# A change to a kernel

A Trainium2 kernel in Tile for eight cores. Each change is traced through the code before it is run; then its result is given, and at the end why.

## The inputs

From the reference program:

~~~python
D_MODEL = 1024
BATCH = 1
SEQ = 1024
DEPTH = 1
HEAD_DIM = 64
FOX_HEADS = 8
DIL_GROUPS = ((128, 1), (512, 4), (2048, 16))
DIL_HEADS_PER_GROUP = 4
DIL_HEADS = DIL_HEADS_PER_GROUP * len(DIL_GROUPS)
D_FF = 4 * D_MODEL
ROPE_THETA = 500000.0
ROPE_DIM = HEAD_DIM // 4
Q_BLOCK = 128
EPS = 1e-6
NEG_INF = -1e30
FOX_W = FOX_HEADS * HEAD_DIM
DIL_W = DIL_HEADS * HEAD_DIM
DIL_OUT_W = DIL_HEADS_PER_GROUP * HEAD_DIM
IN_SPLIT_SIZES = (FOX_W, FOX_W, FOX_W, FOX_HEADS, DIL_W, DIL_W, DIL_W, D_MODEL, D_MODEL)
D_IN = sum(IN_SPLIT_SIZES)
kernel_name = 'hybrid_fox_dilated_gated_block'
_drawn_inputs = setup_float32
def setup_float32(seed: int = 0) -> dict:
    key = jax.random.key(0)
    ks = jax.random.split(key, 12)
    f32 = jnp.float32
    def nrm(k, shape, fan_in):
        return jax.random.normal(k, shape, f32) * (fan_in ** -0.5)
    return {
        'x': jax.random.normal(ks[0], (BATCH, SEQ, D_MODEL), f32),
        'norm_attn_g': 1.0 + 0.02 * jax.random.normal(ks[1], (DEPTH, D_MODEL), f32),
        'w_in': nrm(ks[2], (DEPTH, D_MODEL, D_IN), D_MODEL),
        'b_forget': 2.0 + 0.5 * jax.random.normal(ks[3], (DEPTH, FOX_HEADS), f32),
        'w_branch_a': nrm(ks[4], (DEPTH, FOX_W, D_MODEL), FOX_W),
        'w_branch_b': nrm(ks[5], (DEPTH, DIL_OUT_W, D_MODEL), DIL_OUT_W),
        'w_out': nrm(ks[6], (DEPTH, D_MODEL, D_MODEL), D_MODEL),
        'norm_mlp_g': 1.0 + 0.02 * jax.random.normal(ks[7], (DEPTH, D_MODEL), f32),
        'w_up': nrm(ks[8], (DEPTH, D_MODEL, D_FF), D_MODEL),
        'w_down': nrm(ks[9], (DEPTH, D_FF, D_MODEL), D_FF),
        'norm_final_g': 1.0 + 0.02 * jax.random.normal(ks[10], (D_MODEL,), f32),
    }
def setup_float32(seed=0):
    import zlib
    import numpy as np
    out = dict(_drawn_inputs(seed))
    spreads = {}
    factors = {'norm_attn_g': 6.822, 'norm_mlp_g': 8.932, 'norm_final_g': 8.483}
    for name, (base, spread) in spreads.items():
        noise = np.random.default_rng([zlib.crc32(name.encode()), seed]).standard_normal(out[name].shape)
        drawn = base * np.exp(spread * noise) if base else spread * noise
        out[name] = __import__('jax').numpy.asarray(drawn.astype(out[name].dtype))
    for name, factor in factors.items():
        out[name] = (out[name] * factor).astype(out[name].dtype)
    return out
def setup_inputs():
    return {k: jnp.asarray(v).astype(jnp.bfloat16) for k, v in setup_float32(0).items()}
~~~

## The kernel

This version passes the check below.

~~~python
import numpy as np
import concourse.bass as bass
from concourse import mybir
F32 = mybir.dt.float32
BF16 = mybir.dt.bfloat16
F16 = mybir.dt.float16
ACT = mybir.ActivationFunctionType
ALU = mybir.AluOpType
AX = mybir.AxisListType
NEG = -1.0e30
EPS = 1e-6
NW = 15
GROUPS = [list(range(8))]
def input_shard_spec():
    return {}
def _np_bf16():
    import ml_dtypes
    return ml_dtypes.bfloat16
def _tables():
    i = np.arange(128)
    tau = np.where(i < 64, 2 * i, 2 * (i - 64) + 1)
    m = np.arange(128)
    out = {}
    out["ident"] = np.eye(128)
    ok = tau[None, :] <= tau[:, None]
    out["fS"] = np.where(ok, 0, NEG)
    out["fT"] = np.where(ok.T, 0, NEG)
    d = m[:, None] - m[None, :]
    g2 = [np.where((d % 8 == 0) & (d + 128 * j >= 0), 0, NEG) for j in (3, 2, 1, 0)]
    g1 = [np.where((d % 2 == 0) & (d + 128 * j >= 0) & (d + 128 * j <= 256), 0, NEG) for j in (0, 1, 2)]
    MS, MT = [], []
    for p in range(2):
        g0 = {}
        for e in (-1, 0, 1):
            diff = (2 * m + p)[:, None] - (128 * e + tau)[None, :]
            g0[e] = np.where((diff >= 0) & (diff <= 128), 0, NEG)
        blocks = g2 + [g0[0], g0[1], g1[0], g1[1], g0[-1], g1[2]]
        MS.append(np.concatenate(blocks, 1))
        MT.append(np.concatenate([b.T for b in blocks], 1))
    out["MS"] = np.stack(MS)
    out["MT"] = np.stack(MT)
    inv = np.power(np.float32(500000.0), -np.arange(8, dtype=np.float32) * 2.0 / 16)
    def cs(t):
        a = (t.astype(np.float32)[..., None] * inv).astype(np.float32)
        c, s_ = np.cos(a), np.sin(a)
        return np.concatenate([c, c, s_, s_], -1).astype(np.float32)
    ropeA = cs(128 * np.arange(8)[None, :] + tau[:, None]).reshape(128, 256)
    ropeB = np.stack([cs(2 * (128 * np.arange(4)[None, :] + m[:, None]) + p).reshape(128, 128) for p in range(2)])
    tri = (tau[:, None] <= tau[None, :]).astype(np.float32)
    return out, np.concatenate([tri, np.ones((128, 128), np.float32), ropeA], 1), ropeB
def kernel(tc, ins, outs):
    nc = tc.nc
    x = ins["x"]
    w_in = ins["w_in"][0].rearrange("(k p) c -> p k c", p=128)
    wa_d = ins["w_branch_a"][0].rearrange("(k p) c -> p k c", p=128)
    wb_d = ins["w_branch_b"][0].rearrange("(k p) c -> p k c", p=128)
    wo_d = ins["w_out"][0].rearrange("(k p) c -> p k c", p=128)
    wu_d = ins["w_up"][0].rearrange("(k p) c -> p k c", p=128)
    wd_d = ins["w_down"][0].rearrange("(k p) c -> p k c", p=128)
    out = outs[0]
    bf = _np_bf16()
    tabs, tri_np, ropeB_np = _tables()
    inl = {k: nc.inline_tensor(np.ascontiguousarray(v.astype(bf)), name="tb_" + k) for k, v in tabs.items()}
    qk_np = np.zeros((64, 5632), np.float16)
    qk_np[1:4, 0:1024] = 64.0
    qk_np[0, 2048:4096] = 64.0
    inl_qk = nc.inline_tensor(qk_np, name="tb_qk")
    inl_tri = nc.inline_tensor(np.ascontiguousarray(tri_np.astype(np.float32)), name="tb_tri")
    inl_rb = nc.inline_tensor(np.ascontiguousarray(ropeB_np), name="tb_ropeb")
    from contextlib import ExitStack
    st = ExitStack()
    with st:
        cst = st.enter_context(tc.sbuf_pool(name="cst", bufs=1))
        wk = st.enter_context(tc.sbuf_pool(name="wk", bufs=1))
        w8 = st.enter_context(tc.sbuf_pool(name="w8", bufs=NW))
        ps = st.enter_context(tc.psum_pool(name="ps", bufs=2))
        BUFS = {"s": 3, "t": 2, "v": 1, "m": 1, "g": 1}
        def P(tag, name, shape=(128, 512), dt=F32):
            return ps.tile(list(shape), dt, name=name, tag=tag, bufs=BUFS[tag])
        def slot(name, shape, dt=BF16):
            return w8.tile(list(shape), dt, name=name, tag="w")
        ld = nc.sync.dma_start
        st.enter_context(tc.manual_schedule())
        chain = []
        def after(ins, name):
            tc.add_manual_dep(ins.ins, name, mybir.DependencyInfo(mybir.DependencyClass.Sync, mybir.DependencyReason.DATA),
                              reason="pace")
        def bulk(out_, in_, gate=None):
            n = out_.shape[1] // 2
            for h in range(2):
                d = ld(out=out_[:, h * n:(h + 1) * n, :], in_=in_[:, h * n:(h + 1) * n, :])
                if len(chain) >= 2:
                    after(d, chain[-2].ins.name)
                if gate is not None:
                    after(d, gate.ins.name)
                chain.append(d)
        xt = []
        def load_x(R, n=1):
            xv = x[0, R * 128:(R + n) * 128, :].rearrange("(r i w) d -> w i r d", w=2, i=64)
            for w in range(2):
                ld(out=xs_[R // 4][w * 64:(w + 1) * 64, R % 4:R % 4 + n, :], in_=xv[w])
            for q in range(R, R + n):
                xt.append(xs_[q // 4][:, q % 4, :])
        nc.scalar.preload_act_table_set("natural_log_exp_and_others")
        xs_ = [slot("xA", [128, 4, 1024]), slot("xB", [128, 4, 1024])]
        load_x(0)
        ident = cst.tile([128, 128], BF16, name="ident")
        ld(out=ident[:], in_=inl["ident"][:, :])
        g1v = cst.tile([128, 8], BF16, name="g1v")
        ld(out=g1v[:], in_=ins["norm_attn_g"][0].rearrange("(k p) -> p k", p=128))
        load_x(1)
        load_x(2, 2)
        pid = nc.sync.partition_id()
        par = pid % 2
        hj = pid // 2
        f64 = pid * 64
        j64 = hj * 64
        QB, KB, VB = 1544, 2312, 3080
        GA = 3848
        WA = slot("WA", [128, 8, 336])
        WB = slot("WB", [128, 8, 448])
        def lw(t, c, off, n=64):
            ld(out=t[:, :, c:c + n], in_=w_in[:, :, bass.ds(off, n)], allow_slow_non_contiguous=True)
        lw(WA, 0, j64 + VB)
        lw(WA, 64, f64 + 1024)
        lw(WA, 128, j64 + KB)
        lw(WA, 192, pid + 1536, 1)
        bfor = cst.tile([128, 1], BF16, name="bfor")
        ld(out=bfor[:], in_=ins["b_forget"][0:1, bass.ds(pid, 1)].to_broadcast([128, 1]))
        load_x(4, 2)
        load_x(6, 2)
        lw(WA, 208, f64)
        lw(WA, 272, f64 + 512)
        hTa = slot("hTa", [128, 4, 1024], F16)
        hTb = slot("hTb", [128, 4, 1024], F16)
        hown = slot("hown", [128, 8, 512], F16)
        def hk(k):
            return (hTa if k < 4 else hTb)[:, k % 4, :]
        idh = cst.tile([128, 128], F16, name="idh")
        nc.vector.tensor_copy(idh[:], ident[:])
        nhalf = cst.tile([128, 1], F32, name="nhalf")
        nc.vector.memset(nhalf[:], -0.5)
        QK = cst.tile([128, 5632], F16, name="QK")
        qf, kf, k0 = QK[:, 0:1024], QK[:, 1024:2048], QK[:, 2048:3072]
        k1, k2 = QK[:, 3072:3584], QK[:, 3584:4096]
        qD = QK[:, 4096:5632].rearrange("p (g c) -> p g c", g=3)
        aA = cst.tile([128, 8, 216], F16, name="aA")
        aB = cst.tile([128, 4, 450], F16, name="aB")
        F4 = cst.tile([128, 8, 4], F16, name="F4")
        xrA = wk.tile([128, 8, 65], F32, name="xrA")
        xrB = wk.tile([128, 4, 5, 16], F32, name="xrB")
        zf = wk.tile([128, 8], F32, name="zf")
        one8 = wk.tile([128, 8], F32, name="one8")
        G = nc.gpsimd
        def memsets():
            G.memset(aA[:].rearrange("p r (a c) -> p r a c", a=3)[:, :, 0:2, 64:65], 1.0)
            G.memset(aB[:, :, 384:385], 1.0)
            G.memset(aB[:, :, 449:450], 1.0)
            G.memset(F4[:, :, 0:1], 64.0)
            G.memset(one8[:], 1.0)
        wd = []
        def load_wd(i, gate=None):
            n_, c = i // 4, i % 4
            t = slot("wd%d" % i, [128, 8, 512])
            bulk(t[:], wd_d[:, c * 8:(c + 1) * 8, n_ * 512:(n_ + 1) * 512], gate)
            wd.append(t)
        dgs = {}
        def stats(R):
            ss = wk.tile([128, 1], F32, name="ss", tag="ss", bufs=4)
            junk = wk.tile([128, 1024], BF16, name="junk", tag="junk", bufs=2)
            nc.scalar.activation(junk[:], xt[R], ACT.Square, accum_out=ss[:])
            rr = wk.tile([128, 1], F32, name="rs", tag="rs", bufs=4)
            G.tensor_scalar(ss[:], ss[:], 1.0 / 1024, EPS, ALU.mult, ALU.add)
            G.tensor_tensor(rr[:], ss[:], nhalf[:], ALU.pow)
            dgs[R] = rr
        def diag(R):
            dg = wk.tile([128, 128], F16, name="dg", tag="dg", bufs=3)
            nc.vector.tensor_scalar(dg[:], ident[:], dgs[R][:], None, ALU.mult)
            dgs[R] = dg
        def flip(R):
            t, dg = xt[R], dgs[R]
            pa, pb = P("s", "pxa", (128, 4, 128)), P("s", "pxb", (128, 4, 128))
            for k in range(8):
                nc.tensor.matmul((pa if k < 4 else pb)[:, k % 4, :], t[:, k * 128:(k + 1) * 128], dg[:], start=True, stop=True)
            cols = slice(R * 128, (R + 1) * 128)
            nc.vector.tensor_tensor(hTa[:, :, cols], pa[:], g1v[:, 0:4].unsqueeze(2).to_broadcast([128, 4, 128]), ALU.mult)
            nc.vector.tensor_tensor(hTb[:, :, cols], pb[:], g1v[:, 4:8].unsqueeze(2).to_broadcast([128, 4, 128]), ALU.mult)
        def owncopy(R):
            G.tensor_copy(hown[:, 0:4, R * 64:(R + 1) * 64], hTa[:, :, bass.ds(pv * 64 + R * 128, 64)])
            G.tensor_copy(hown[:, 4:8, R * 64:(R + 1) * 64], hTb[:, :, bass.ds(pv * 64 + R * 128, 64)])
        def projA(R):
            pA = P("t", "pA")
            for k in range(8):
                nc.tensor.matmul(pA[:, 0:193], hk(k)[:, R * 128:(R + 1) * 128], WA[:, k, 0:193], start=(k == 0), stop=(k == 7))
            nc.scalar.copy(aA[:, R, :].rearrange("p (a c) -> p a c", a=3)[:, :, 0:64], pA[:, 0:192].rearrange("p (a c) -> p a c", a=3))
            nc.scalar.copy(xrA[:, R, :], pA[:, 128:193])
        def projQK(h):
            pq = P("s", "pq")
            for k in range(8):
                nc.tensor.matmul(pq[:], WA[:, k, 208:336], hk(k)[:, h * 512:(h + 1) * 512], start=(k == 0), stop=(k == 7))
            nc.scalar.mul(qf[0:64, h * 512:(h + 1) * 512], pq[0:64, :], 0.125)
            nc.vector.tensor_copy(kf[0:64, h * 512:(h + 1) * 512], pq[64:128, :])
        for i, o_ in enumerate((QB, QB + 256, QB + 512, KB + 256, KB + 512, VB + 256, VB + 512)):
            lw(WB, i * 64, j64 + o_)
        pv = nc.gpsimd.partition_id() % 2
        ld(out=QK[64:128, :], in_=inl_qk[:, :])
        rB = cst.tile([128, 4, 32], F32, name="rB")
        ld(out=rB[:].rearrange("p a b -> p (a b)"), in_=inl_rb[bass.ds(par, 1), :, :].rearrange("o p c -> (o p) c"))
        tri = cst.tile([128, 512], F32, name="tri")
        ld(out=tri[:], in_=inl_tri[:, :])
        def rope(xr, cos, sin, o1, o2, shp, nm, lo, hi):
            A_ = wk.tile(shp, F32, name="rpA" + nm)
            B_ = wk.tile(shp, F32, name="rpB" + nm)
            G.tensor_tensor(A_[:], xr, cos, ALU.mult)
            G.tensor_tensor(B_[:], xr, sin, ALU.mult)
            G.tensor_tensor(o1, lo(A_), hi(B_), ALU.subtract)
            G.tensor_tensor(o2, hi(A_), lo(B_), ALU.add)
        def projB(b):
            pB = [None]
            def part(k0_, k1_):
                if k0_ == 0:
                    pB[0] = P("s", "pB")
                for k in range(k0_, k1_):
                    nc.tensor.matmul(pB[0][:, 0:448], hown[:, k, b * 128:(b + 1) * 128], WB[:, k, :], start=(k == 0), stop=(k == 7))
                if k1_ == 8:
                    nc.scalar.copy(aB[:, b, 0:384], pB[0][:, 0:384])
                    nc.scalar.copy(aB[:, b, 385:449], pB[0][:, 384:448])
                    nc.scalar.copy(xrB[:, b], pB[0][:, 0:320].rearrange("p (h d) -> p h d", d=64)[:, :, 0:16])
                    qk = aB[:, b, 0:320].rearrange("p (h d) -> p h d", d=64)
                    rope(xrB[:, b], rB[:, b, 0:16].unsqueeze(1).to_broadcast([128, 5, 16]),
                         rB[:, b, 16:32].unsqueeze(1).to_broadcast([128, 5, 16]),
                         qk[:, :, 0:8], qk[:, :, 8:16], [128, 5, 16], "b", lambda t: t[:, :, 0:8], lambda t: t[:, :, 8:16])
            return [lambda: part(0, 4), lambda: part(4, 8)]
        fillB = [projB(b) for b in range(4)]
        wz = wk.tile([128, 512], BF16, name="wz")
        nc.vector.memset(wz[:], 0.0)
        for i in range(8):
            pz = P("t", "pz")
            nc.tensor.matmul(pz[:], wz[:, 0:128], wz[:], start=True, stop=True)
        stats(0)
        stats(1)
        memsets()
        diag(0)
        flip(0)
        stats(2)
        diag(1)
        flip(1)
        diag(2)
        for R in range(7):
            if R + 3 < 8:
                stats(R + 3)
            if R + 2 < 8:
                flip(R + 2)
            projA(R)
            if R + 3 < 8:
                diag(R + 3)
            owncopy(R)
            if R == 4:
                projQK(0)
            if R >= 5:
                for f in fillB[R - 5]:
                    f()
        owncopy(7)
        fS = cst.tile([128, 128], BF16, name="fS")
        fT = cst.tile([128, 128], BF16, name="fT")
        ld(out=fS[:], in_=inl["fS"][:, :])
        ld(out=fT[:], in_=inl["fT"][:, :])
        MS = cst.tile([128, 1280], BF16, name="MS")
        MT = cst.tile([128, 1280], BF16, name="MT")
        ld(out=MS[:], in_=inl["MS"][bass.ds(par, 1), :, :].rearrange("o p c -> (o p) c"))
        ld(out=MT[:], in_=inl["MT"][bass.ds(par, 1), :, :].rearrange("o p c -> (o p) c"))
        wgb = slot("wgb", [128, 4096])
        wg = wgb[:, 0:2048].rearrange("p (k c) -> p k c", c=256)
        wb = wgb[:, 2048:4096].rearrange("p (k c) -> p k c", c=1024)
        for i in range(2):
            ld(out=wg[:, :, i * 128:(i + 1) * 128], in_=w_in[:, :, bass.ds(pid * 128 + (GA + i * 1024), 128)])
        xo = cst.tile([128, 1024], BF16, name="xo")
        xv = x[0, bass.ds(pid * 128, 128), :].rearrange("(i w) d -> w i d", w=2)
        for w in range(2):
            ld(out=xo[w * 64:(w + 1) * 64, :], in_=xv[w])
        wa = slot("wa", [128, 4, 1024])
        bulk(wa[:], wa_d)
        bulk(wb, wb_d)
        wo = []
        for n_ in range(2):
            t = slot("wo%d" % n_, [128, 8, 512])
            bulk(t[:], wo_d[:, :, n_ * 512:(n_ + 1) * 512])
            wo.append(t)
        g2v = cst.tile([128, 8], BF16, name="g2v")
        ld(out=g2v[:], in_=ins["norm_mlp_g"][0].rearrange("(k p) -> p k", p=128))
        gfv = cst.tile([128, 1024], BF16, name="gfv")
        ld(out=gfv[:], in_=ins["norm_final_g"][:].unsqueeze(0).to_broadcast([128, 1024]))
        wu = []
        def load_wu(c, gate=None):
            t = slot("wu%d" % c, [128, 8, 512])
            bulk(t[:], wu_d[:, :, c * 512:(c + 1) * 512], gate)
            wu.append(t)
        for c in range(4):
            load_wu(c)
        projA(7)
        rA = tri[:, 256:512].rearrange("p (r c) -> p r c", c=32)
        rope(xrA[:, :, 0:16], rA[:, :, 0:16], rA[:, :, 16:32], aA[:, :, 144:152], aA[:, :, 152:160], [128, 8, 16], "a",
             lambda t: t[:, :, 0:8], lambda t: t[:, :, 8:16])
        az = wk.tile([128, 8], F32, name="az")
        nc.vector.tensor_scalar(zf[:].unsqueeze(2), xrA[:, :, 64:65], bfor[:], None, ALU.add)
        nc.vector.tensor_scalar(az[:], zf[:], -1.0, None, ALU.mult)
        nc.vector.tensor_tensor(az[:], az[:], zf[:], ALU.min)
        nc.scalar.activation(az[:], az[:], ACT.Exp)
        nc.scalar.activation(az[:], az[:], ACT.Ln, bias=1.0)
        nc.scalar.preload_act_table_set("exp_and_others")
        lf = wk.tile([128, 8], F32, name="lf")
        nc.vector.scalar_tensor_tensor(lf[:], zf[:], 0.0, az[:], ALU.min, ALU.subtract)
        cs = wk.tile([128, 8], F32, name="cs")
        nc.vector.tensor_tensor_scan(cs[:], one8[:], lf[:], 0.0, ALU.mult, ALU.add)
        nc.vector.tensor_tensor(cs[:], cs[:], lf[:], ALU.subtract)
        for f in fillB[2]:
            f()
        projQK(1)
        load_wu(4)
        load_wu(5)
        pF = P("m", "pF")
        nc.tensor.matmul(pF[:, 0:8], tri[:, 0:128], lf[:], start=True, stop=False)
        nc.tensor.matmul(pF[:, 0:8], tri[:, 128:256], cs[:], start=False, stop=True)
        nF = wk.tile([128, 8], F32, name="nF")
        nc.vector.tensor_scalar(nF[:], pF[:, 0:8], -1.0 / 64, None, ALU.mult)
        for i in range(3):
            nc.vector.tensor_copy(F4[:, :, 1 + i], nF[:])
            if i < 2:
                nc.vector.tensor_tensor(nF[:], nF[:], F4[:, :, 1 + i], ALU.subtract)
        for f in fillB[3]:
            f()
        fill = []
        gS = cst.tile([128, 8, 256], F16, name="gS")
        def gates(a, h):
            pg = [None]
            def part(k0_, k1_):
                if k0_ == 0:
                    pg[0] = P("s" if a == 0 else "g", "pg")
                for k in range(k0_, k1_):
                    nc.tensor.matmul(pg[0][:], wg[:, k, a * 128:(a + 1) * 128], hk(k)[:, h * 512:(h + 1) * 512], start=(k == 0), stop=(k == 7))
                if k1_ == 8:
                    nc.scalar.activation(gS[:, h * 4:h * 4 + 4, a * 128:(a + 1) * 128], pg[0][:].rearrange("p (s t) -> p s t", s=4), ACT.Tanh, scale=0.5)
            return [lambda: part(0, 4), lambda: part(4, 8)]
        for a in range(2):
            for h in range(2):
                fill += gates(a, h)
        def run_fill(n):
            for _ in range(min(n, len(fill))):
                fill.pop(0)()
        run_fill(4)
        for h in range(2):
            pr = P("t", "pr")
            for b in range(4):
                nc.tensor.matmul(pr[64:68, b * 128:(b + 1) * 128], F4[:, h * 4 + b, :], idh[:], start=True, stop=True)
            (nc.scalar.copy if h else nc.vector.tensor_copy)(kf[64:68, h * 512:(h + 1) * 512], pr[64:68, :])
        def trK0():
            pt0 = P("v", "pt0", (128, 1024), F16)
            for R in range(8):
                nc.tensor.transpose(pt0[0:64, R * 128:(R + 1) * 128], aA[:, R, 144:208], idh[:])
            nc.scalar.copy(k0[0:64, :], pt0[0:64, :])
        def trB1():
            pt1 = P("v", "pt1", (128, 1024), F16)
            pt3 = P("m", "pt3", (128, 1024), F16)
            for b in range(4):
                nc.tensor.transpose(pt1[:, b * 128:(b + 1) * 128], aB[:, b, 0:128], idh[:])
                nc.tensor.transpose(pt3[:, b * 128:(b + 1) * 128], aB[:, b, 128:256], idh[:])
            nc.scalar.mul(qD[0:64, 0, :], pt1[0:64, 0:512], 0.125)
            nc.scalar.mul(qD[0:64, 1, :], pt1[64:128, 0:512], 0.125)
            nc.vector.tensor_scalar(qD[0:64, 2, :], pt3[0:64, 0:512], 0.125, None, ALU.mult)
            nc.vector.tensor_copy(k1[0:64, :], pt3[64:128, 0:512])
        def trB2():
            pt2 = P("v", "pt2", (128, 1024), F16)
            for b in range(4):
                nc.tensor.transpose(pt2[0:64, b * 128:(b + 1) * 128], aB[:, b, 256:320], idh[:])
            nc.vector.tensor_copy(k2[0:64, :], pt2[0:64, 0:512])
        po_cur = {}
        oF = cst.tile([64, 1024], BF16, name="oF")
        oD = cst.tile([64, 512], BF16, name="oD")
        def put_mrow(mx, q_ap, ncol):
            negm = wk.tile([128, 1], F16, name="negm", tag="negm", bufs=4)
            if ncol == 1:
                nc.vector.tensor_scalar(negm[:], mx[:, 0:1], -1.0 / 64, None, ALU.mult)
            elif ncol == 2:
                nc.vector.tensor_scalar(negm[:], mx[:, 0:1], mx[:, 1:2], -1.0 / 64, ALU.max, ALU.mult)
            else:
                nc.vector.tensor_scalar(mx[:, 0:1], mx[:, 0:1], mx[:, 1:2], None, ALU.max)
                nc.vector.tensor_scalar(negm[:], mx[:, 0:1], mx[:, 2:3], -1.0 / 64, ALU.max, ALU.mult)
            return negm
        class Fox:
            def __init__(self, b):
                self.b = b
            def s(self):
                b = self.b
                n = 128 * (b + 1)
                mx = wk.tile([128, 4], F32, name="mx", tag="mx", bufs=4)
                nb_ = 0
                for c0 in range(0, n, 512):
                    w_ = min(512, n - c0)
                    t = P("s", "sf")
                    last = c0 + w_ == n
                    nc.tensor.matmul(t[:, 0:w_], qf[:, b * 128:(b + 1) * 128], kf[:, c0:c0 + w_], start=True, stop=not last)
                    if last:
                        nc.tensor.matmul(t[:, w_ - 128:w_], ident[:], fS[:], start=False, stop=True)
                    nc.vector.reduce_max(mx[:, nb_:nb_ + 1], t[:, 0:w_], axis=AX.X)
                    nb_ += 1
                self.negm = put_mrow(mx, None, nb_)
            def m(self):
                pm = P("m", "pm")
                nc.tensor.matmul(pm[64:65, 0:128], self.negm[:], idh[:], start=True, stop=True)
                nc.scalar.copy(qf[64:65, self.b * 128:(self.b + 1) * 128], pm[64:65, 0:128])
            def t(self):
                b = self.b
                self.p = []
                for c0 in range(0, b + 1, 4):
                    e = min(c0 + 4, b + 1)
                    t = P("t", "sTf")
                    for kt in range(c0, e):
                        o_ = t[:, (kt - c0) * 128:(kt - c0 + 1) * 128]
                        nc.tensor.matmul(o_, kf[:, kt * 128:(kt + 1) * 128], qf[:, b * 128:(b + 1) * 128], start=True, stop=kt != b)
                        if kt == b:
                            nc.tensor.matmul(o_, ident[:], fT[:], start=False, stop=True)
                    pT = wk.tile([128, 512], BF16, name="pT", tag="pT", bufs=8)
                    nc.scalar.activation(pT[:, 0:(e - c0) * 128], t[:, 0:(e - c0) * 128], ACT.Exp)
                    self.p.append(pT)
            def v(self):
                b = self.b
                po = P("v", "poF", (128, 65))
                for kt in range(b + 1):
                    nc.tensor.matmul(po[:], self.p[kt // 4][:, (kt % 4) * 128:(kt % 4 + 1) * 128], aA[:, kt, 72:137],
                                     start=(kt == 0), stop=(kt == b))
                fin_o(po, otF, b)
        otF = wk.tile([128, 8, 64], BF16, name="otF")
        otD = wk.tile([128, 4, 64], BF16, name="otD")
        def fin_o(po, ot, b):
            rc = wk.tile([128, 1], F32, name="rc1", tag="rc1", bufs=4)
            nc.vector.reciprocal(rc[:], po[:, 64:65])
            nc.vector.tensor_scalar(ot[:, b, :], po[:, 0:64], rc[:], None, ALU.mult)
        def flip_o(ot, dst, b0, b1):
            pt = P("g", "pto", (128, 1024), BF16)
            for b in range(b0, b1):
                nc.tensor.transpose(pt[0:64, (b - b0) * 128:(b - b0 + 1) * 128], ot[:, b, :], ident[:])
            nc.vector.tensor_copy(dst[:, b0 * 128:b1 * 128], pt[0:64, 0:(b1 - b0) * 128])
        class Dil:
            def __init__(self, b):
                self.b = b
                g2 = [(k2, (b - j) * 128, 2, aB[:, b - j, 385:450]) for j in range(b, -1, -1)]
                g0 = {e: (k0, (2 * b + e) * 128, 0, aA[:, 2 * b + e, 0:65]) for e in (-1, 0, 1) if 2 * b + e >= 0}
                g1 = {j: (k1, (b - j) * 128, 1, aB[:, b - j, 320:385]) for j in range(min(b, 2) + 1)}
                it = g2 + [g0[0], g0[1], g1[0]]
                if b >= 1:
                    it += [g1[1], g0[-1]]
                if b >= 2:
                    it += [g1[2]]
                self.it = it
                self.m0 = (3 - b) * 128
            def chunks(self):
                for c0 in range(0, len(self.it), 4):
                    yield c0, self.it[c0:c0 + 4]
            def s(self):
                b = self.b
                mx = wk.tile([128, 4], F32, name="mx", tag="mx", bufs=4)
                nb_ = 0
                for c0, its in self.chunks():
                    t = P("s", "sd")
                    w_ = 128 * len(its)
                    for i, (kk, ko, g, vv) in enumerate(its):
                        nc.tensor.matmul(t[:, i * 128:(i + 1) * 128], qD[:, g, b * 128:(b + 1) * 128], kk[:, ko:ko + 128], start=True, stop=True)
                    jk = wk.tile([128, 512], BF16, name="jk", tag="junk", bufs=2)
                    nc.vector.tensor_tensor_reduce(jk[:, 0:w_], t[:, 0:w_], MS[:, self.m0 + c0 * 128:self.m0 + c0 * 128 + w_], 1.0, -3.0e38,
                                                   ALU.add, ALU.max, accum_out=mx[:, nb_:nb_ + 1])
                    nb_ += 1
                self.negm = put_mrow(mx, None, nb_)
            def m(self):
                pm = P("m", "pmD")
                nc.tensor.matmul(pm[64:65, 0:128], self.negm[:], idh[:], start=True, stop=True)
                nc.scalar.copy(qD[64:65, :, self.b * 128:(self.b + 1) * 128], pm[64:65, 0:128].unsqueeze(1).to_broadcast([1, 3, 128]))
            def t(self):
                b = self.b
                self.p = []
                for c0, its in self.chunks():
                    t = P("t", "sTd")
                    w_ = 128 * len(its)
                    for i, (kk, ko, g, vv) in enumerate(its):
                        mo = self.m0 + (c0 + i) * 128
                        nc.tensor.matmul(t[:, i * 128:(i + 1) * 128], kk[:, ko:ko + 128], qD[:, g, b * 128:(b + 1) * 128],
                                         start=True, stop=False)
                        nc.tensor.matmul(t[:, i * 128:(i + 1) * 128], ident[:], MT[:, mo:mo + 128], start=False, stop=True)
                    pT = wk.tile([128, 512], BF16, name="pT", tag="pT", bufs=8)
                    nc.scalar.activation(pT[:, 0:w_], t[:, 0:w_], ACT.Exp)
                    self.p.append(pT)
            def v(self):
                b = self.b
                po = P("v", "poD", (128, 65))
                n = len(self.it)
                for i, (kk, ko, g, vv) in enumerate(self.it):
                    nc.tensor.matmul(po[:], self.p[i // 4][:, (i % 4) * 128:(i % 4 + 1) * 128], vv, start=(i == 0), stop=(i == n - 1))
                fin_o(po, otD, b)
        def a2a(dst, src):
            with tc.collective(replica_groups=GROUPS, shared_outs=[dst], sems=1) as cc:
                (recv,) = cc.sems
                cc.remote_dma_broadcast_einops(dst, src, remote_sem=recv, rearrange="R p S f -> S p R f")
                cc.wait_inc(recv, 16, acquire=[dst])
        gR = cst.tile([128, 8, 256], F16, name="gR")
        rF = cst.tile([64, 8, 128], BF16, name="rF")
        rD = cst.tile([64, 8, 64], BF16, name="rD")
        pkF = wk.tile([128, 4, 128], BF16, name="pkF")
        def pack_f():
            rFv = rF[:].rearrange("p (i a) f -> p i a f", a=2)
            nc.vector.tensor_copy(pkF[64:128], rFv[:, :, 1])
            nc.vector.tensor_copy(pkF[0:64], rFv[:, :, 0])
        items = [Fox(b) for b in range(8)] + [Dil(b) for b in (3, 2, 1, 0)]
        N_ = len(items)
        ys = []
        def ya_part(h):
            t = P("s", "ya", (128, 4, 128))
            for r in range(4):
                c = (h * 4 + r) * 128
                for k in range(4):
                    nc.tensor.matmul(t[:, r, :], wa[:, k, c:c + 128], pkF[:, k, :], start=(k == 0), stop=(k == 3))
            ys.append(t)
        pre = {2: trK0, 3: trB1, 4: trB2, 7: lambda: flip_o(otF, oF, 0, 4), 10: lambda: flip_o(otF, oF, 4, 8),
               13: lambda: flip_o(otD, oD, 1, 4)}
        for i in range(N_ + 2):
            if i in pre:
                pre[i]()
            if i < N_:
                items[i].s()
            if i % 3:
                run_fill(1)
            if 1 <= i < N_ + 1:
                items[i - 1].m()
            if i == 12:
                pack_f()
                ya_part(0)
            if i == 13:
                ya_part(1)
            if 2 <= i:
                items[i - 2].v()
            if 1 <= i < N_ + 1:
                items[i - 1].t()
            if i == 10:
                a2a(rF[:], oF[:].rearrange("p (s f) -> p s f", s=8))
            if i == 11:
                run_fill(99)
                a2a(gR[:], gS[:])
        flip_o(otD, oD, 0, 1)
        a2a(rD[:], oD[:].rearrange("p (s f) -> p s f", s=8))
        m1 = wk.tile([128, 8, 128], BF16, name="m1", tag="xt", bufs=3)
        m2 = wk.tile([128, 8, 128], BF16, name="m2", tag="xt", bufs=3)
        mixT = wk.tile([128, 8, 128], BF16, name="mixT", tag="xt", bufs=3)
        pkD = wk.tile([128, 2, 128], BF16, name="pkD")
        rDv = rD[:].rearrange("p (i a w) f -> p i a w f", a=2, w=2)
        pkDv = pkD[:].rearrange("p i (w f) -> p i w f", w=2)
        id2 = cst.tile([128, 128], BF16, name="id2")
        nc.vector.tensor_scalar(id2[:], ident[:], 2.0, None, ALU.mult)
        pos = [P("t", "pw", (128, 4, 128)) for _ in range(2)]
        def gate(dst, h, a, t):
            hs = slice(h * 4, h * 4 + 4)
            nc.vector.scalar_tensor_tensor(dst[:, hs], gR[:, hs, a * 128:(a + 1) * 128], 1.0, t[:], ALU.add, ALU.mult)
        gate(m1, 0, 0, ys[0])
        for i in range(2):
            nc.scalar.copy(pkDv[0:64, i], rDv[:, i, 0])
            got = nc.vector.tensor_copy(pkDv[64:128, i], rDv[:, i, 1])
        gate(m1, 1, 0, ys[1])
        load_wu(6, got)
        load_wu(7, got)
        for i in range(3):
            load_wd(i)
        for h in range(2):
            t = P("s", "yb", (128, 4, 128))
            for r in range(4):
                c = (h * 4 + r) * 128
                for k in range(2):
                    nc.tensor.matmul(t[:, r, :], wb[:, k, c:c + 128], pkD[:, k, :], start=(k == 0), stop=(k == 1))
            hs = slice(h * 4, h * 4 + 4)
            gate(m2, h, 1, t)
            nc.vector.tensor_tensor(mixT[:, hs], m1[:, hs], m2[:, hs], ALU.add)
        load_wd(3)
        for r in range(8):
            t = pos[r // 4]
            nc.tensor.matmul(t[:, r % 4, :], xo[:, r * 128:(r + 1) * 128], id2[:], start=True, stop=False)
            for k in range(8):
                nc.tensor.matmul(t[:, r % 4, :], wo[r // 4][:, k, (r % 4) * 128:(r % 4 + 1) * 128], mixT[:, k, :], start=False, stop=(k == 7))
        x1g = wk.tile([128, 8, 128], BF16, name="x1g", tag="xt", bufs=3)
        x1h = wk.tile([128, 8, 128], F16, name="x1h", tag="xt", bufs=3)
        g2h = cst.tile([128, 8], F32, name="g2h")
        nc.vector.tensor_scalar(g2h[:], g2v[:], 0.5, None, ALU.mult)
        for h in range(2):
            hs = slice(h * 4, h * 4 + 4)
            nc.vector.tensor_tensor(x1g[:, hs], pos[h][:], g2h[:, hs].unsqueeze(2).to_broadcast([128, 4, 128]), ALU.mult)
            nc.scalar.mul(x1h[:, hs], pos[h][:], 0.5)
        for i in range(4, 7):
            load_wd(i)
        uT = slot("uT", [128, 32, 128])
        x1t = wk.tile([128, 1024], F32, name="x1t", tag="f4", bufs=2)
        ss2 = wk.tile([128, 1], F32, name="ss2")
        r2 = wk.tile([128, 1], F32, name="r2")
        for c in range(8):
            pu = P("s", "pu", (128, 4, 128))
            for f in range(4):
                for k in range(8):
                    nc.tensor.matmul(pu[:, f, :], wu[c][:, k, f * 128:(f + 1) * 128], x1g[:, k, :], start=(k == 0), stop=(k == 7))
            ur = wk.tile([128, 4, 128], F32, name="ur", tag="rc", bufs=2)
            nc.scalar.activation(ur[:], pu[:], ACT.Relu)
            nc.vector.tensor_tensor(uT[:, c * 4:c * 4 + 4, :], ur[:], ur[:], ALU.mult)
            if c == 1:
                load_wd(7)
                pt = P("g", "ptx", (128, 1024), F16)
                for r in range(8):
                    nc.tensor.transpose(pt[:, r * 128:(r + 1) * 128], x1h[:, r, :], idh[:])
                nc.vector.tensor_copy(x1t[:], pt[:])
                junk = wk.tile([128, 1024], BF16, name="junk", tag="junk", bufs=2)
                nc.scalar.activation(junk[:], x1t[:], ACT.Square, accum_out=ss2[:])
                nc.vector.tensor_scalar(ss2[:], ss2[:], 1.0 / 1024, EPS, ALU.mult, ALU.add)
                nc.vector.reciprocal(r2[:], ss2[:])
        ally0 = slot("ally0", [128, 8, 512])
        ally1 = slot("ally1", [128, 8, 512])
        rall = cst.tile([128, 8, 1], F32, name="rall")
        ss3 = wk.tile([128, 3], F32, name="ss3")
        r3 = wk.tile([128, 1], F32, name="r3")
        sd = wk.tile([128, 1024], BF16, name="sd", tag="xt", bufs=3)
        x2 = wk.tile([128, 1024], F32, name="x2", tag="f4", bufs=2)
        pieces = [(0, 512), (512, 256), (768, 256)]
        dsts = [ally0[:], ally1[:].rearrange("p r c -> p (r c)")[:, 0:2048].rearrange("p (r c) -> p r c", r=8),
                ally1[:].rearrange("p r c -> p (r c)")[:, 2048:4096].rearrange("p (r c) -> p r c", r=8)]
        with tc.collective(replica_groups=GROUPS, shared_outs=[ally0[:], ally1[:], rall[:]], sems=4) as cc:
            sems = cc.sems
            for j, (c0, w_) in enumerate(pieces):
                pd = P("t", "pd")
                for f in range(32):
                    t = wd[(c0 // 512) * 4 + f // 8]
                    nc.tensor.matmul(pd[:, 0:w_], uT[:, f, :], t[:, f % 8, c0 % 512:c0 % 512 + w_], start=(f == 0), stop=(f == 31))
                nc.vector.scalar_tensor_tensor(x2[:, c0:c0 + w_], pd[:, 0:w_], r2[:], x1t[:, c0:c0 + w_], ALU.mult, ALU.add)
                junk = wk.tile([128, 1024], BF16, name="junk", tag="junk", bufs=2)
                nc.scalar.activation(junk[:, 0:w_], x2[:, c0:c0 + w_], ACT.Square, accum_out=ss3[:, j:j + 1])
                nc.vector.tensor_tensor(sd[:, c0:c0 + w_], x2[:, c0:c0 + w_], gfv[:, c0:c0 + w_], ALU.mult)
                if j == 2:
                    nc.vector.tensor_scalar(ss3[:, 0:1], ss3[:, 0:1], ss3[:, 1:2], ss3[:, 2:3], ALU.add, ALU.add)
                    nc.vector.tensor_scalar(ss3[:, 0:1], ss3[:, 0:1], 1.0 / 1024, EPS, ALU.mult, ALU.add)
                    G.tensor_tensor(r3[:], ss3[:, 0:1], nhalf[:], ALU.pow)
                cc.remote_dma_broadcast_einops(dsts[j], sd[:, c0:c0 + w_], remote_sem=sems[j], repeat="R p f -> S p R f")
            cc.remote_dma_broadcast_einops(rall[:], r3[:], remote_sem=sems[3], repeat="R p f -> S p R f")
            for j in range(3):
                cc.wait_inc(sems[j], 16, acquire=[dsts[j]])
            cc.wait_inc(sems[3], 16, acquire=[rall[:]])
        ov = out[0].rearrange("(s i w) d -> w i s d", i=64, w=2)
        ys = [slot("y0", [128, 4, 1024]), slot("y1", [128, 4, 1024])]
        for R in range(8):
            y = ys[R // 4][:, R % 4, :]
            rs = rall[:, R, :]
            nc.vector.tensor_scalar(y[:, 0:512], ally0[:, R, :], rs, None, ALU.mult)
            nc.scalar.activation(y[:, 512:768], dsts[1][:, R, :], ACT.Copy, scale=rs)
            nc.scalar.activation(y[:, 768:1024], dsts[2][:, R, :], ACT.Copy, scale=rs)
            if R % 2 == 1:
                for w in range(2):
                    ld(out=ov[w][:, R - 1:R + 1, :], in_=ys[R // 4][w * 64:(w + 1) * 64, R % 4 - 1:R % 4 + 1, :])
~~~

## The check

Each version is built for the chip and then run in the instruction-level simulator with its race detector on. The run must end, and the outputs must be finite and agree with the reference within bounds. A version can fail by a data race, a semaphore race, a deadlock, NaN or inf, wrong values, a read of memory that it has not written, or a refusal by the build. The simulator fills memory that was never written with NaN and refuses most reads of bytes that still belong to an earlier tile. Tile gives a tile its slot at its first write; tiles of one tag take their slots in the order in which the code first writes them, while other ready work may be reordered; a deadlock over slots is found when the kernel is built. The race detector takes semaphore waits and drains, with what follows from them, as order. Queue order serves between TensorE's matmuls and transposes, except in the row-tile case below; on another engine it does not order a compute instruction's write after an earlier compute instruction's read, whatever the distance. It also counts as data races, when nothing orders them, two engines on one PSUM bank and 32-partition quadrant, reads included; two matmuls from different row tiles of one tiling mode into one bank and quadrant; and two Pool instructions in which different Q7 cores both read or both write the same 16 partitions, the cores being counted from each operand's start partition. A wait on an engine's compute instruction covers its earlier compute instructions. Most reads of SBUF or PSUM bytes last written under another tensor's name are refused, padding included.

## Change 1, to the kernel above

~~~diff
--- before.py
+++ after.py
@@ -98,10 +98,15 @@
         def load_x(R, n=1):
             xv = x[0, R * 128:(R + n) * 128, :].rearrange("(r i w) d -> w i r d", w=2, i=64)
             for w in range(2):
-                ld(out=xs_[R // 4][w * 64:(w + 1) * 64, R % 4:R % 4 + n, :], in_=xv[w])
+                (nc.scalar.dma_start if w and R == 0 else ld)(out=xs_[R // 4][w * 64:(w + 1) * 64, R % 4:R % 4 + n, :], in_=xv[w])
             for q in range(R, R + n):
                 xt.append(xs_[q // 4][:, q % 4, :])
         nc.scalar.preload_act_table_set("natural_log_exp_and_others")
+        wz = wk.tile([128, 512], BF16, name="wz")
+        nc.vector.memset(wz[:], 0.0)
+        for i in range(8):
+            pz = P("t", "pz")
+            nc.tensor.matmul(pz[:], wz[:, 0:128], wz[:], start=True, stop=True)
         xs_ = [slot("xA", [128, 4, 1024]), slot("xB", [128, 4, 1024])]
         load_x(0)
         ident = cst.tile([128, 128], BF16, name="ident")
@@ -137,9 +142,11 @@
         def hk(k):
             return (hTa if k < 4 else hTb)[:, k % 4, :]
         idh = cst.tile([128, 128], F16, name="idh")
+        nhalf = cst.tile([128, 1], F32, name="nhalf")
+        epsv = cst.tile([128, 1], F32, name="epsv")
+        nc.vector.memset(nhalf[:], -0.5)
+        nc.vector.memset(epsv[:], EPS)
         nc.vector.tensor_copy(idh[:], ident[:])
-        nhalf = cst.tile([128, 1], F32, name="nhalf")
-        nc.vector.memset(nhalf[:], -0.5)
         QK = cst.tile([128, 5632], F16, name="QK")
         qf, kf, k0 = QK[:, 0:1024], QK[:, 1024:2048], QK[:, 2048:3072]
         k1, k2 = QK[:, 3072:3584], QK[:, 3584:4096]
@@ -170,11 +177,15 @@
             junk = wk.tile([128, 1024], BF16, name="junk", tag="junk", bufs=2)
             nc.scalar.activation(junk[:], xt[R], ACT.Square, accum_out=ss[:])
             rr = wk.tile([128, 1], F32, name="rs", tag="rs", bufs=4)
-            G.tensor_scalar(ss[:], ss[:], 1.0 / 1024, EPS, ALU.mult, ALU.add)
-            G.tensor_tensor(rr[:], ss[:], nhalf[:], ALU.pow)
+            if R < 2:
+                nc.scalar.activation(rr[:], ss[:], ACT.Ln, bias=epsv[:], scale=1.0 / 1024)
+                nc.scalar.activation(rr[:], rr[:], ACT.Exp, scale=-0.5)
+            else:
+                G.tensor_scalar(ss[:], ss[:], 1.0 / 1024, EPS, ALU.mult, ALU.add)
+                G.tensor_tensor(rr[:], ss[:], nhalf[:], ALU.pow)
             dgs[R] = rr
         def diag(R):
-            dg = wk.tile([128, 128], F16, name="dg", tag="dg", bufs=3)
+            dg = wk.tile([128, 128], F16, name="dg", tag="dg", bufs=4)
             nc.vector.tensor_scalar(dg[:], ident[:], dgs[R][:], None, ALU.mult)
             dgs[R] = dg
         def flip(R):
@@ -232,34 +243,26 @@
                          qk[:, :, 0:8], qk[:, :, 8:16], [128, 5, 16], "b", lambda t: t[:, :, 0:8], lambda t: t[:, :, 8:16])
             return [lambda: part(0, 4), lambda: part(4, 8)]
         fillB = [projB(b) for b in range(4)]
-        wz = wk.tile([128, 512], BF16, name="wz")
-        nc.vector.memset(wz[:], 0.0)
-        for i in range(8):
-            pz = P("t", "pz")
-            nc.tensor.matmul(pz[:], wz[:, 0:128], wz[:], start=True, stop=True)
-        stats(0)
-        stats(1)
-        memsets()
+        for R in range(4):
+            stats(R)
+            if R == 1:
+                memsets()
         diag(0)
+        diag(1)
         flip(0)
-        stats(2)
-        diag(1)
+        diag(2)
         flip(1)
-        diag(2)
         for R in range(7):
             if R + 3 < 8:
-                stats(R + 3)
+                diag(R + 3)
             if R + 2 < 8:
                 flip(R + 2)
             projA(R)
-            if R + 3 < 8:
-                diag(R + 3)
+            if R + 4 < 8:
+                stats(R + 4)
             owncopy(R)
-            if R == 4:
+            if R == 5:
                 projQK(0)
-            if R >= 5:
-                for f in fillB[R - 5]:
-                    f()
         owncopy(7)
         fS = cst.tile([128, 128], BF16, name="fS")
         fT = cst.tile([128, 128], BF16, name="fT")
@@ -313,8 +316,6 @@
         cs = wk.tile([128, 8], F32, name="cs")
         nc.vector.tensor_tensor_scan(cs[:], one8[:], lf[:], 0.0, ALU.mult, ALU.add)
         nc.vector.tensor_tensor(cs[:], cs[:], lf[:], ALU.subtract)
-        for f in fillB[2]:
-            f()
         projQK(1)
         load_wu(4)
         load_wu(5)
@@ -327,9 +328,9 @@
             nc.vector.tensor_copy(F4[:, :, 1 + i], nF[:])
             if i < 2:
                 nc.vector.tensor_tensor(nF[:], nF[:], F4[:, :, 1 + i], ALU.subtract)
-        for f in fillB[3]:
+        for f in fillB[0]:
             f()
-        fill = []
+        fill = fillB[1] + fillB[2] + fillB[3]
         gS = cst.tile([128, 8, 256], F16, name="gS")
         def gates(a, h):
             pg = [None]
@@ -347,7 +348,6 @@
         def run_fill(n):
             for _ in range(min(n, len(fill))):
                 fill.pop(0)()
-        run_fill(4)
         for h in range(2):
             pr = P("t", "pr")
             for b in range(4):
@@ -436,7 +436,7 @@
             nc.vector.reciprocal(rc[:], po[:, 64:65])
             nc.vector.tensor_scalar(ot[:, b, :], po[:, 0:64], rc[:], None, ALU.mult)
         def flip_o(ot, dst, b0, b1):
-            pt = P("g", "pto", (128, 1024), BF16)
+            pt = P("s", "pto", (128, 1024), BF16)
             for b in range(b0, b1):
                 nc.tensor.transpose(pt[0:64, (b - b0) * 128:(b - b0 + 1) * 128], ot[:, b, :], ident[:])
             nc.vector.tensor_copy(dst[:, b0 * 128:b1 * 128], pt[0:64, 0:(b1 - b0) * 128])
@@ -518,22 +518,29 @@
                 for k in range(4):
                     nc.tensor.matmul(t[:, r, :], wa[:, k, c:c + 128], pkF[:, k, :], start=(k == 0), stop=(k == 3))
             ys.append(t)
-        pre = {2: trK0, 3: trB1, 4: trB2, 7: lambda: flip_o(otF, oF, 0, 4), 10: lambda: flip_o(otF, oF, 4, 8),
+        id2 = cst.tile([128, 128], BF16, name="id2")
+        G.tensor_scalar(id2[:], ident[:], 2.0, None, ALU.mult)
+        pos = []
+        def seeds():
+            for h in range(2):
+                t = P("t", "pw", (128, 4, 128))
+                for r in range(4):
+                    c = (h * 4 + r) * 128
+                    nc.tensor.matmul(t[:, r, :], xo[:, c:c + 128], id2[:], start=(r == 0), stop=False)
+                pos.append(t)
+        pre = {4: trK0, 5: trB1, 6: trB2, 7: lambda: flip_o(otF, oF, 0, 4), 10: lambda: flip_o(otF, oF, 4, 8),
                13: lambda: flip_o(otD, oD, 1, 4)}
         for i in range(N_ + 2):
+            if 1 <= i < N_ + 1:
+                items[i - 1].m()
+            if i < N_:
+                items[i].s()
             if i in pre:
                 pre[i]()
-            if i < N_:
-                items[i].s()
-            if i % 3:
-                run_fill(1)
-            if 1 <= i < N_ + 1:
-                items[i - 1].m()
+            run_fill(2 if i < 4 else 1)
             if i == 12:
                 pack_f()
                 ya_part(0)
-            if i == 13:
-                ya_part(1)
             if 2 <= i:
                 items[i - 2].v()
             if 1 <= i < N_ + 1:
@@ -545,15 +552,14 @@
                 a2a(gR[:], gS[:])
         flip_o(otD, oD, 0, 1)
         a2a(rD[:], oD[:].rearrange("p (s f) -> p s f", s=8))
+        ya_part(1)
+        seeds()
         m1 = wk.tile([128, 8, 128], BF16, name="m1", tag="xt", bufs=3)
         m2 = wk.tile([128, 8, 128], BF16, name="m2", tag="xt", bufs=3)
         mixT = wk.tile([128, 8, 128], BF16, name="mixT", tag="xt", bufs=3)
         pkD = wk.tile([128, 2, 128], BF16, name="pkD")
         rDv = rD[:].rearrange("p (i a w) f -> p i a w f", a=2, w=2)
         pkDv = pkD[:].rearrange("p i (w f) -> p i w f", w=2)
-        id2 = cst.tile([128, 128], BF16, name="id2")
-        nc.vector.tensor_scalar(id2[:], ident[:], 2.0, None, ALU.mult)
-        pos = [P("t", "pw", (128, 4, 128)) for _ in range(2)]
         def gate(dst, h, a, t):
             hs = slice(h * 4, h * 4 + 4)
             nc.vector.scalar_tensor_tensor(dst[:, hs], gR[:, hs, a * 128:(a + 1) * 128], 1.0, t[:], ALU.add, ALU.mult)
@@ -576,11 +582,11 @@
             gate(m2, h, 1, t)
             nc.vector.tensor_tensor(mixT[:, hs], m1[:, hs], m2[:, hs], ALU.add)
         load_wd(3)
-        for r in range(8):
-            t = pos[r // 4]
-            nc.tensor.matmul(t[:, r % 4, :], xo[:, r * 128:(r + 1) * 128], id2[:], start=True, stop=False)
-            for k in range(8):
-                nc.tensor.matmul(t[:, r % 4, :], wo[r // 4][:, k, (r % 4) * 128:(r % 4 + 1) * 128], mixT[:, k, :], start=False, stop=(k == 7))
+        for kh in range(2):
+            for r in range(8):
+                t = pos[r // 4]
+                for k in range(kh * 4, kh * 4 + 4):
+                    nc.tensor.matmul(t[:, r % 4, :], wo[r // 4][:, k, (r % 4) * 128:(r % 4 + 1) * 128], mixT[:, k, :], start=False, stop=(k == 7 and r % 4 == 3))
         x1g = wk.tile([128, 8, 128], BF16, name="x1g", tag="xt", bufs=3)
         x1h = wk.tile([128, 8, 128], F16, name="x1h", tag="xt", bufs=3)
         g2h = cst.tile([128, 8], F32, name="g2h")
@@ -595,11 +601,18 @@
         x1t = wk.tile([128, 1024], F32, name="x1t", tag="f4", bufs=2)
         ss2 = wk.tile([128, 1], F32, name="ss2")
         r2 = wk.tile([128, 1], F32, name="r2")
+        pus = {}
+        def up(c, k0_, k1_):
+            if k0_ == 0:
+                pus[c] = P("s", "pu", (128, 4, 128))
+            for f in range(4):
+                for k in range(k0_, k1_):
+                    nc.tensor.matmul(pus[c][:, f, :], wu[c][:, k, f * 128:(f + 1) * 128], x1g[:, k, :], start=(f == 0 and k == 0), stop=(f == 3 and k == 7))
+        up(0, 0, 4)
+        up(1, 0, 4)
         for c in range(8):
-            pu = P("s", "pu", (128, 4, 128))
-            for f in range(4):
-                for k in range(8):
-                    nc.tensor.matmul(pu[:, f, :], wu[c][:, k, f * 128:(f + 1) * 128], x1g[:, k, :], start=(k == 0), stop=(k == 7))
+            up(c, 4 if c < 2 else 0, 8)
+            pu = pus[c]
             ur = wk.tile([128, 4, 128], F32, name="ur", tag="rc", bufs=2)
             nc.scalar.activation(ur[:], pu[:], ACT.Relu)
             nc.vector.tensor_tensor(uT[:, c * 4:c * 4 + 4, :], ur[:], ur[:], ALU.mult)
@@ -620,9 +633,10 @@
         r3 = wk.tile([128, 1], F32, name="r3")
         sd = wk.tile([128, 1024], BF16, name="sd", tag="xt", bufs=3)
         x2 = wk.tile([128, 1024], F32, name="x2", tag="f4", bufs=2)
-        pieces = [(0, 512), (512, 256), (768, 256)]
-        dsts = [ally0[:], ally1[:].rearrange("p r c -> p (r c)")[:, 0:2048].rearrange("p (r c) -> p r c", r=8),
-                ally1[:].rearrange("p r c -> p (r c)")[:, 2048:4096].rearrange("p (r c) -> p r c", r=8)]
+        pieces = [(0, 512), (512, 384), (896, 128)]
+        a1 = ally1[:].rearrange("p r c -> p (r c)")
+        dsts = [ally0[:], a1[:, 0:3072].rearrange("p (r c) -> p r c", r=8), a1[:, 3072:4096].rearrange("p (r c) -> p r c", r=8)]
+        nc.scalar.preload_act_table_set("natural_log_exp_and_others")
         with tc.collective(replica_groups=GROUPS, shared_outs=[ally0[:], ally1[:], rall[:]], sems=4) as cc:
             sems = cc.sems
             for j, (c0, w_) in enumerate(pieces):
@@ -634,10 +648,12 @@
                 junk = wk.tile([128, 1024], BF16, name="junk", tag="junk", bufs=2)
                 nc.scalar.activation(junk[:, 0:w_], x2[:, c0:c0 + w_], ACT.Square, accum_out=ss3[:, j:j + 1])
                 nc.vector.tensor_tensor(sd[:, c0:c0 + w_], x2[:, c0:c0 + w_], gfv[:, c0:c0 + w_], ALU.mult)
+                if j == 1:
+                    nc.vector.tensor_scalar(ss3[:, 0:1], ss3[:, 0:1], ss3[:, 1:2], 1.0 / 1024, ALU.add, ALU.mult)
+                    nc.vector.tensor_scalar(ss3[:, 0:1], ss3[:, 0:1], EPS, None, ALU.add)
                 if j == 2:
-                    nc.vector.tensor_scalar(ss3[:, 0:1], ss3[:, 0:1], ss3[:, 1:2], ss3[:, 2:3], ALU.add, ALU.add)
-                    nc.vector.tensor_scalar(ss3[:, 0:1], ss3[:, 0:1], 1.0 / 1024, EPS, ALU.mult, ALU.add)
-                    G.tensor_tensor(r3[:], ss3[:, 0:1], nhalf[:], ALU.pow)
+                    nc.scalar.activation(r3[:], ss3[:, 2:3], ACT.Ln, bias=ss3[:, 0:1], scale=1.0 / 1024)
+                    nc.scalar.activation(r3[:], r3[:], ACT.Exp, scale=-0.5)
                 cc.remote_dma_broadcast_einops(dsts[j], sd[:, c0:c0 + w_], remote_sem=sems[j], repeat="R p f -> S p R f")
             cc.remote_dma_broadcast_einops(rall[:], r3[:], remote_sem=sems[3], repeat="R p f -> S p R f")
             for j in range(3):
@@ -645,12 +661,14 @@
             cc.wait_inc(sems[3], 16, acquire=[rall[:]])
         ov = out[0].rearrange("(s i w) d -> w i s d", i=64, w=2)
         ys = [slot("y0", [128, 4, 1024]), slot("y1", [128, 4, 1024])]
+        done = 0
         for R in range(8):
             y = ys[R // 4][:, R % 4, :]
             rs = rall[:, R, :]
             nc.vector.tensor_scalar(y[:, 0:512], ally0[:, R, :], rs, None, ALU.mult)
-            nc.scalar.activation(y[:, 512:768], dsts[1][:, R, :], ACT.Copy, scale=rs)
-            nc.scalar.activation(y[:, 768:1024], dsts[2][:, R, :], ACT.Copy, scale=rs)
-            if R % 2 == 1:
+            nc.scalar.activation(y[:, 512:896], dsts[1][:, R, :], ACT.Copy, scale=rs)
+            nc.vector.tensor_scalar(y[:, 896:1024], dsts[2][:, R, :], rs, None, ALU.mult)
+            if R in (0, 1, 3, 5, 7):
                 for w in range(2):
-                    ld(out=ov[w][:, R - 1:R + 1, :], in_=ys[R // 4][w * 64:(w + 1) * 64, R % 4 - 1:R % 4 + 1, :])
+                    (nc.gpsimd.dma_start if w else ld)(out=ov[w][:, done:R + 1, :], in_=ys[R // 4][w * 64:(w + 1) * 64, done % 4:R % 4 + 1, :])
+                done = R + 1
~~~

### Trace

1. Hunks in order.
 - `load_x`: the second half of row block 0 goes through the ACT queue into xA partitions 64-127.
 - `wz` and eight warm-up matmuls move to the front (tag "t").
 - `epsv` is new, and the memsets now precede the `idh` copy.
 - `stats` uses Ln and Exp for R<2; "dg" goes from 3 to 4 slots.
 - The front loop is reordered: `diag(R+3)`, `flip(R+2)`, `projA(R)`, `stats(R+4)`. `projQK(0)` moves to R==5.
 - `fillB[1..3]` joins `fill`; `run_fill(4)` is dropped.
 - `pto` moves from tag "g" to "s".
 - `id2` is made on Pool; `seeds()` is new; `pre` and the item loop are reordered; `ya_part(1)` moves after the last all-to-all.
 - The output projection is split by `kh`, with the seeds outside.
 - `up(c, k0_, k1_)` splits the up-projection.
 - The tail pieces become 512, 384 and 128; r3 comes from Ln and Exp; the output stores change.

2. Front. `stats(0..3)` fill four "ss" and four "rs" slots. `stats(4)` at R=0 needs the slot of rs 0, whose reader `diag(0)` stands earlier. `diag(3)` at R=0 takes the fourth dg slot; `diag(4)` at R=1 takes dg 0's, last read by `flip(0)`. At R=4 the trip runs `diag(7)`, `flip(6)`, `projA(4)` and no stats. At R=6 only `projA(6)` and `owncopy(6)` remain, after `flip(7)` at R=5. `diag(4)` follows `stats(4)`, so no name in `dgs` is missing.

3. Is the Ln/Exp statistic equal? `Ln(ss/1024 + epsv)` then `Exp(-0.5 * rr)` gives the same power. The preloaded set holds both exp and ln by the Trainium skill (ScalarE: Activation LUTs), and `epsv` is memset on VectorE before the call. The error of hundreds of ULP is far below bf16 rounding.

4. SBUF, in padded bytes per partition. The w pool is 15*8192 = 122880. The cst pool with `epsv` comes to 46016 (QK 11264, aA 3456, aB 3616, masks 5632, gS and gR 8192, and the rest). The wk pool comes to 41824 (pT 8192, f4 8192, xt 6144, junk 4096, rc 4096, dg 1024, and the rest). The sum is 210720 against about 212992 usable. The growth is 288 bytes, so it fits.

5. Does the delayed `fillB` leave a reader early? `fillB[0]` runs before the item loop. `run_fill(2)` at i=0, 1, 2 runs B1, B2, B3. `trB1` at i=5 reads aB for all four blocks, already written in code. At i=3 both halves of the first a=0 gate run; i=4 and i=5 run the second; i=6 to 9 run the a=1 gates. `run_fill(99)` at i=11 finds nothing, and gS is complete before its exchange. k0, k1, k2 and qD come at i=4 to 6, before the first `Dil.s` at i=8.

6. Tag "s", three banks. At i=4, pg stays open; at i=5, Fox 5 takes two sf chunks (768 columns); then part two closes pg. The sf banks are freed by `reduce_max`, so nothing cycles. Tag "g" holds only a=1 pg and later `ptx`.

7. End of the loop: ya0 at i=12 holds one "s" bank until `gate(m1, 0, 0, ys[0])`. `pto` at i=13 and the last `pto` take others; then ya1 is the fourth first write with ya0 still live. Could the slots run out? Each `pto` is freed by its VectorE copy, which stands earlier, and slots come from a free pool, so ya1 takes a `pto` bank. Even if it waited for ya0, that gate needs gR and not ya1. At yb0 both ya banks have had their gates in code. This closes on the free-pool allocation.

8. Moving `items[i-1].m()` ahead of `items[i].s()`: negm was made in the previous trip, and m writes row 64 of columns of block i-1, while s reads block i. `flip_o(otF, oF, 0, 4)` at i=7 reads blocks finished at i=5; at i=10 it reads Fox 7, done at i=9; at i=13 it reads Dil 3, 2, 1, done by i=12. In "v", pt0 at i=4 precedes that trip's `poF` and is freed by `k0`'s copy. In "m", pt3 follows pm of i=5, read by ScalarE just before.

9. PSUM bits in `seeds`: `start=(r == 0)` clears the bits of the whole bank on all four quadrants, so r=1..3 overwrite where the bit is clear, as the Trainium skill states (PSUM). Each tile owns its own bank. Then kh=0 and kh=1 add k=0..3 and k=4..7 on set bits. Each column gets the seed plus eight products. No other "t" tile is first written until `pd`, after the x1g and x1h reads free the pos banks.

10. `up`: c=0 and c=1 open two separate "s" banks, and only f=0, k=0 has start. With k range 0-4, f=1..3 first overwrite cleared columns and then accumulate; k range 4-8 adds. For c=2, start falls on the first of 32 matmuls, and for c=7 likewise. Stop falls on f=3, k=7, the last issued. Each column is complete before Relu reads.

11. Slot tag "w": fifteen first tiles through wu3. wu4 and wu5 take slots of xA, xB and WA, whose last reads precede. hTa, hTb, WB and hown are done by i=9, so wu6, wu7 and wd0-2 have five slots. uT waits for wu0, which `up(0, 4, 8)` finishes before its first write.

12. Pool `id2`: bf16 SBUF to SBUF, both operands from partition 0, so core shares match. TensorE's read waits through Tile.

13. Tail: dsts[1] spans 8*384 = 3072 and dsts[2] 8*128 = 1024 of 4096, disjoint. ss3 column 0 becomes (s0+s1)/1024, then + EPS at j=1; at j=2 Ln takes s2/1024 plus that bias. Columns 0, 1, 2 are each written before being read, and the table set is reloaded before.

14. Stores: R=0 sends 0:1, R=1 sends 1:2, R=3 sends 2:4, R=5 sends 4:6 (slots 0:2), R=7 sends 6:8 (slots 2:4). All rows go once; the GpSimd queue does a plain bf16 copy, and the DMA page allows it.

15. Forecast: no fault found. The riskiest access is the start-less matmul into the columns of a shared bank in `seeds` and `up`; it closes on `start=(r == 0)` and `start=(f == 0 and k == 0)` being the first issued in that bank. What remains is the "s" count around ya1. A pass is expected.

Verdict before the run: it passes the check (chance of passing: 80 in 100).

### Result

The version passed the check.

## Why change 1 passed

A near version deadlocked:

~~~text
concourse.bass_interp.DeadlockException: Deadlock detected!
Tile pto_877 (needed by I-878, InstMatmult from kernel.py::441) is waiting for a slot of tag 'g' of pool 'ps' (bufs=1); all of that tag's slots are held by pg_837.
If the tiles on a line above must be live at the same time, raise bufs= for their tag or give some of them another tag.
Core 0, ins I-879, InstMatmult from kernel.py::441 deadlocked waiting for instruction I-878, InstMatmult from kernel.py::441 to start in instruction I-879
Core 0, ins I-880, InstMatmult from kernel.py::441 deadlocked waiting for instruction I-878, InstMatmult from kernel.py::441 to start in instruction I-880
[cut]
~~~

From that version to this one:

~~~diff
--- before.py
+++ after.py
@@ -437,5 +437,5 @@
             nc.vector.tensor_scalar(ot[:, b, :], po[:, 0:64], rc[:], None, ALU.mult)
         def flip_o(ot, dst, b0, b1):
-            pt = P("g", "pto", (128, 1024), BF16)
+            pt = P("s", "pto", (128, 1024), BF16)
             for b in range(b0, b1):
                 nc.tensor.transpose(pt[0:64, (b - b0) * 128:(b - b0 + 1) * 128], ot[:, b, :], ident[:])
@@ -527,5 +527,5 @@
                 for r in range(4):
                     c = (h * 4 + r) * 128
-                    nc.tensor.matmul(t[:, r, :], xo[:, c:c + 128], id2[:], start=True, stop=False)
+                    nc.tensor.matmul(t[:, r, :], xo[:, c:c + 128], id2[:], start=(r == 0), stop=False)
                 pos.append(t)
         pre = {4: trK0, 5: trB1, 6: trB2, 7: lambda: flip_o(otF, oF, 0, 4), 10: lambda: flip_o(otF, oF, 4, 8),
@@ -587,5 +587,5 @@
                 t = pos[r // 4]
                 for k in range(kh * 4, kh * 4 + 4):
-                    nc.tensor.matmul(t[:, r % 4, :], wo[r // 4][:, k, (r % 4) * 128:(r % 4 + 1) * 128], mixT[:, k, :], start=False, stop=(k == 7))
+                    nc.tensor.matmul(t[:, r % 4, :], wo[r // 4][:, k, (r % 4) * 128:(r % 4 + 1) * 128], mixT[:, k, :], start=False, stop=(k == 7 and r % 4 == 3))
         x1g = wk.tile([128, 8, 128], BF16, name="x1g", tag="xt", bufs=3)
         x1h = wk.tile([128, 8, 128], F16, name="x1h", tag="xt", bufs=3)
@@ -608,5 +608,5 @@
             for f in range(4):
                 for k in range(k0_, k1_):
-                    nc.tensor.matmul(pus[c][:, f, :], wu[c][:, k, f * 128:(f + 1) * 128], x1g[:, k, :], start=(k == 0), stop=(k == 7))
+                    nc.tensor.matmul(pus[c][:, f, :], wu[c][:, k, f * 128:(f + 1) * 128], x1g[:, k, :], start=(f == 0 and k == 0), stop=(f == 3 and k == 7))
         up(0, 0, 4)
         up(1, 0, 4)
~~~

The place where this version could most easily have broken is tag "g", which has one PSUM slot. `fill` holds 14 parts, six from `fillB[1]` to `fillB[3]` and eight from the gates. The first four trips run two parts each, so i=3 ends the first a=0 gate, and i=4 and i=5 run the second. At i=6 the first half of an a=1 gate opens `pg` in "g". At i=7 `pre[i]()` calls `flip_o(otF, oF, 0, 4)` before `run_fill`, which would issue the second half.

With `pt = P("g", "pto", ...)` that transpose waits for the slot, and the matmuls that must end before the gate's Tanh reads `pg` and frees it come later on TensorE. The near version's message names this: `pto_877` waits while `pg_837` holds tag 'g'; `pg_837` is the gate opened at i=6, since the other a=1 gate opens at i=8 and closes at i=9, between the flips at i=7 and i=10. Here `P("s", "pto", ...)` takes a slot of "s", whose a=0 gates have both closed by i=5. The rule comes from the message.

The near version's `start=True` in `seeds` and `start=(k == 0)` in `up` would also have cleared bits of sums still open in the same bank, by the Trainium skill (PSUM). Its deadlock hid that (not run). `start=(r == 0)` and `start=(f == 0 and k == 0)` prevent it here.

On a chip. No chip run of this version is shown, and a pass in the simulator leaves that open.

The trace in hindsight. The forecast was right. Steps 5, 6, 7, 9 and 10 decide it: the trip count of the gates, the users of tag "g", the "s" slots, and the start flags. 

Step 6 says that "g" "holds only a=1 pg and later `ptx`", which is true, but the trace did not ask what `pto` would meet in "g" at i=7, where a gate stands half done. Step 7 leaned on a free pool of slots, though it also gave a second ground, that `ya0`'s gate does not need ya1. The pass settles the last step's doubt over the "s" count around ya1, for the build and the simulator.

To carry over. When a PSUM accumulation is split into halves issued in different loop trips, list every tile of its tag first written between the halves and compare with `bufs`. Also check that no later `start` in that bank clears its bits before the second half.
